# A change to a kernel

A Trainium2 kernel in Tile. Each change is traced through the code before it is run; then its result is given, and at the end why.

## The inputs

From the reference program:

~~~python
D_MODEL = 1024
BATCH = 1
SEQ = 2048
DEPTH = 2
N_A_LAYERS = DEPTH // 2
N_B_LAYERS = DEPTH - N_A_LAYERS
GLA_HEADS = 4
GLA_KEY_DIM = D_MODEL // 2
GLA_VAL_DIM = D_MODEL
GLA_HEAD_K = GLA_KEY_DIM // GLA_HEADS
GLA_HEAD_V = GLA_VAL_DIM // GLA_HEADS
GLA_GATE_RANK = 16
GLA_GATE_NORMALIZER = 16.0
GLA_CHUNK = 64
GLA_SPLITS = [GLA_KEY_DIM, 2 * GLA_KEY_DIM, 2 * GLA_KEY_DIM + GLA_VAL_DIM, 2 * GLA_KEY_DIM + 2 * GLA_VAL_DIM]
GLA_IN_DIM = 2 * GLA_KEY_DIM + 2 * GLA_VAL_DIM + GLA_GATE_RANK
SB_HEADS = 16
SB_HEAD_DIM = D_MODEL // SB_HEADS
SB_WIDTH = SB_HEADS * SB_HEAD_DIM
SB_QBLOCK = 128
RMS_EPS = 1e-6
kernel_name = 'yoco_gla_stickbreaking_adaln'
_first_inputs = setup_inputs
_narrow_inputs = setup_inputs
~~~

The reference program's inputs, by name, type and shape:

~~~text
x: float32 [1, 2048, 1024]
c: float32 [1, 1024]
norm_gain: float32 [2, 1024]
w_ada: float32 [2, 1024, 3072]
b_ada: float32 [2, 3072]
gla_w_in: float32 [1, 1024, 3088]
gla_w_gk2: float32 [1, 16, 512]
gla_b_gk: float32 [1, 512]
gla_o_gain: float32 [1, 256]
gla_w_out: float32 [1, 1024, 1024]
kv_gain: float32 [1024]
kv_w_ada: float32 [1024, 2048]
kv_b_ada: float32 [2048]
w_kv: float32 [1024, 2048]
sb_w_in: float32 [1, 1024, 2048]
sb_w_out: float32 [1, 1024, 1024]
final_gain: float32 [1024]
~~~

## The kernel

This version passes the check below.

~~~python
from contextlib import ExitStack
import numpy as np
import concourse.bass as bass
import concourse.tile as tile
from concourse import mybir
from concourse._compat import with_exitstack
F32 = mybir.dt.float32
F32R = mybir.dt.float32r
AF = mybir.ActivationFunctionType
ALU = mybir.AluOpType
PSUM = bass.MemoryType.PSUM
DRAM = bass.MemoryType.DRAM
P = 128
D = 1024
KT = D // P
SEQ = 2048
TG = 512
NG = SEQ // TG
GH = 4
GV = 256
SBP = 8
EPS = 1e-6
VECS = (("c", 8), ("b_ada", 48), ("norm_gain", 16), ("kv_b_ada", 16), ("kv_gain", 8),
        ("final_gain", 8), ("b_gk", 4), ("o_gain", 2))
GN = 16.0
QS = 128.0 ** -0.5
SCALE_B = 64.0 ** -0.5
@with_exitstack
def yoco_kernel(ctx: ExitStack, tc: tile.TileContext, I: dict, O: dict):
    nc = tc.nc
    cpool = ctx.enter_context(tc.tile_pool(name="cpool", bufs=1))
    act = ctx.enter_context(tc.tile_pool(name="act", bufs=12))
    wraw = ctx.enter_context(tc.tile_pool(name="wraw", bufs=3))
    wsp = ctx.enter_context(tc.tile_pool(name="wsp", bufs=10))
    m4 = ctx.enter_context(tc.tile_pool(name="m4", bufs=14))
    m2 = ctx.enter_context(tc.tile_pool(name="m2", bufs=22))
    pl = ctx.enter_context(tc.tile_pool(name="pl", bufs=4, space=PSUM))
    pz = ctx.enter_context(tc.tile_pool(name="pz", bufs=2, space=PSUM))
    pw = ctx.enter_context(tc.tile_pool(name="pw", bufs=2, space=PSUM))
    po = pl
    dram = ctx.enter_context(tc.tile_pool(name="dram", bufs=1, space=DRAM))
    def t2(name, dt=F32):
        return m2.tile([P, TG], dt, tag="m2", name=name)
    def t4(name, shape, dt=F32):
        return m4.tile(shape, dt, tag="m4", name=name)
    def tact(name):
        return act.tile([P, 2, TG], F32R, tag="act", name=name)
    def bank(pool, name):
        return pool.tile([P, 512], F32, tag=pool.name, name=name)
    ctx.enter_context(tc.manual_schedule(engines={mybir.EngineType.PE}))
    ident = cpool.tile([P, P], F32, tag="ident", name="ident")
    nc.gpsimd.memset(ident, 1.0)
    nc.gpsimd.affine_select(ident, ident, pattern=[[-1, P]], compare_op=ALU.is_equal,
                            fill=0.0, base=0, channel_multiplier=1)
    mean_d = cpool.tile([P, P], F32, tag="mean_d", name="mean_d")
    nc.vector.memset(mean_d, 1.0 / D)
    mean_v = cpool.tile([P, P], F32, tag="mean_v", name="mean_v")
    nc.vector.memset(mean_v, 1.0 / GV)
    ones = cpool.tile([P, 1], F32, tag="ones", name="ones")
    nc.vector.memset(ones, 1.0)
    epsc = cpool.tile([P, 1], F32, tag="epsc", name="epsc")
    nc.vector.memset(epsc, EPS)
    vecs = cpool.tile([P, sum(n for _, n in VECS)], F32, tag="vecs", name="vecs")
    nc.sync.dma_start(vecs, I["vecs"])
    off, V = 0, {}
    for name, n in VECS:
        V[name] = vecs[:, off:off + n]
        off += n
    c_col, b_ada, norm_gain = V["c"], V["b_ada"], V["norm_gain"]
    kv_b_ada, kv_gain, final_gain = V["kv_b_ada"], V["kv_gain"], V["final_gain"]
    b_gk, o_gain = V["b_gk"], V["o_gain"]
    s_col = cpool.tile([P, KT], F32, tag="s_col", name="s_col")
    nc.scalar.activation(s_col, c_col, AF.Sigmoid)
    nc.vector.tensor_tensor(s_col, s_col, c_col, op=ALU.mult)
    mods = {}
    def load_half(name, src, hf):
        raw = wraw.tile([P, 4, 256], F32, tag="wraw", name=f"wr_{name}_{hf}")
        nc.sync.dma_start(raw, src[:, 4 * hf:4 * hf + 4, :])
        hi = wsp.tile([P, 4, 256], F32R, tag="wsp", name=f"wh_{name}_{hf}")
        lo = wsp.tile([P, 4, 256], F32R, tag="wsp", name=f"wl_{name}_{hf}")
        return raw, hi, lo
    def load_split(name, src):
        out = []
        for hf in range(2):
            raw, hi, lo = load_half(name, src, hf)
            nc.scalar.activation(hi, raw, AF.Copy)
            nc.vector.tensor_tensor(lo, raw, hi.bitcast(F32), op=ALU.subtract)
            out += [(hi[:, j], lo[:, j]) for j in range(4)]
        return out
    def load_scaled(name, src, out, mod, acc):
        a, b = mod
        for hf in range(2):
            raw, hi, lo = load_half(name, src, hf)
            out += [(hi[:, j], lo[:, j]) for j in range(4)]
            for j in range(4):
                kt = 4 * hf + j
                s = a[:, kt:kt + 1]
                nc.scalar.activation(hi[:, j], raw[:, j], AF.Copy, scale=s)
                nc.vector.scalar_tensor_tensor(lo[:, j], raw[:, j], s, hi[:, j].bitcast(F32),
                                               op0=ALU.mult, op1=ALU.subtract)
                s = b[:, kt:kt + 1]
                if kt == 0:
                    nc.vector.tensor_scalar(acc, raw[:, j], s, None, op0=ALU.mult)
                else:
                    nc.vector.scalar_tensor_tensor(acc, raw[:, j], s, acc, op0=ALU.mult, op1=ALU.add)
                yield
    def mm3(out, w, blk, x, order=range(KT), first=True, last=True):
        end = len(order) - 1
        for i, kt in enumerate(order):
            hi, lo = w[kt]
            hi = hi[:, blk * P:(blk + 1) * P]
            lo = lo[:, blk * P:(blk + 1) * P]
            nc.tensor.matmul(out, hi, x[kt][0], start=first and i == 0, stop=False)
            nc.tensor.matmul(out, hi, x[kt][1], start=False, stop=False)
            nc.tensor.matmul(out, lo, x[kt][0], start=False, stop=last and i == end)
            yield
    def urgent():
        return tc.high_priority(offset=1000)
    def result(gen):
        while True:
            try:
                next(gen)
            except StopIteration as e:
                return e.value
    def run(gen):
        for _ in gen:
            pass
    def chain(*gens):
        for x in gens:
            yield from x
    def weave(main, *sides):
        for i, _ in enumerate(main):
            for gen, start, every in sides:
                if i >= start and (i - start) % every == 0:
                    next(gen, None)
    def sumsq_steps(name, xs):
        acc = t2(f"ss_{name}")
        for i, x in enumerate(xs):
            if i == 0:
                nc.scalar.activation(acc, x, AF.Square)
            else:
                s = t2(f"sq_{name}_{i}")
                nc.scalar.activation(s, x, AF.Square)
                nc.vector.tensor_tensor(acc, acc, s, op=ALU.add)
            yield
        return acc
    def rstd(name, sq, mean):
        ms = bank(po, f"ms_{name}")
        sq = sq if isinstance(sq, list) else [sq]
        for i, x in enumerate(sq):
            nc.tensor.matmul(ms, mean, x, start=i == 0, stop=i == len(sq) - 1)
        r = t2(f"r_{name}")
        q = t2(f"rq_{name}")
        nc.scalar.activation(r, ms, AF.Ln, bias=epsc)
        nc.scalar.activation(r, r, AF.Exp, scale=-0.5)
        nc.scalar.activation(q, r, AF.Square)
        nc.vector.scalar_tensor_tensor(q, ms, epsc, q, op0=ALU.add, op1=ALU.mult)
        nc.vector.tensor_scalar(q, q, -0.5, 1.5, op0=ALU.mult, op1=ALU.add)
        nc.vector.tensor_tensor(r, r, q, op=ALU.mult)
        return r
    def split(hi, lo, src):
        nc.scalar.activation(hi, src, AF.Copy)
        nc.vector.tensor_tensor(lo, src, hi.bitcast(F32), op=ALU.subtract)
        return hi, lo
    def ada_rows(name, w, j, pool):
        acc = t4(f"aa_{name}_{j}", [P, D])
        for kt in range(KT):
            raw = pool.tile([P, D], F32, tag=pool.name, name=f"wa_{name}_{j}_{kt}")
            nc.sync.dma_start(raw, w[kt * P:(kt + 1) * P, j * D:(j + 1) * D])
            s = s_col[:, kt:kt + 1]
            if kt == 0:
                nc.vector.tensor_scalar(acc, raw, s, None, op0=ALU.mult)
            else:
                nc.vector.scalar_tensor_tensor(acc, raw, s, acc, op0=ALU.mult, op1=ALU.add)
            yield
        return acc
    def ada_sum(pc, acc):
        for f in range(8):
            nc.tensor.matmul(pc[:, f:f + 1], acc[:, f * P:(f + 1) * P], ones, start=True, stop=True)
    def new_cond(name, n):
        mods[name] = cpool.tile([P, 8 * n], F32, tag=f"cond_{name}", name=f"cond_{name}")
        return mods[name]
    def ada(name, w, b, j0, n):
        cond = new_cond(name, n)
        for j in range(n):
            acc = yield from ada_rows(name, w, j0 + j, wraw)
            for _ in range(3):
                yield
            pc = bank(po, f"pc_{name}_{j}")
            ada_sum(pc, acc)
            nc.vector.tensor_tensor(cond[:, 8 * j:8 * j + 8], pc[:, 0:8],
                                    b[:, 8 * (j0 + j):8 * (j0 + j) + 8], op=ALU.add)
            yield
    def modulation(name, gain, cond):
        a = cpool.tile([P, KT], F32, tag=f"a_{name}", name=f"a_{name}")
        nc.vector.scalar_tensor_tensor(a, cond[:, 8:16], 1.0, gain, op0=ALU.add, op1=ALU.mult)
        return a, cond[:, 0:8]
    x1_d = [dram.tile([P, KT, TG], F32, tag=f"x1_{g}", name=f"x1_{g}") for g in range(NG)]
    xn_d = [dram.tile([P, KT, 2, TG], F32, tag=f"xn_{g}", name=f"xn_{g}") for g in range(NG)]
    og_d = [dram.tile([P, SBP, TG], F32, tag=f"og_{g}", name=f"og_{g}") for g in range(NG)]
    def load_x(g, i, name="x"):
        t = t4(f"{name}_{g}_{i}", [P, 2, TG])
        nc.sync.dma_start(t, I["x"][g][:, 2 * i:2 * i + 2, :])
        return [t[:, 0], t[:, 1]]
    def normed_in(T):
        r = rstd(f"x{T.g}", T.ss, mean_d)
        yield
        yield
        for i in range(4):
            xs = load_x(T.g, i, "xx")
            for j in range(2):
                modulate(T, 2 * i + j, xs[j], r)
                yield
    def modulate(T, kt, src, r):
        a, b = mods["l0m"]
        a, b = a[:, kt:kt + 1], b[:, kt:kt + 1]
        name = f"h_{T.g}_{kt}"
        h = tact(name) if kt < 4 else t4(name, [P, 2, TG], F32R)
        xn = t2(f"xn_{T.g}_{kt}")
        if r is not None:
            nc.vector.tensor_tensor(xn, src, r, op=ALU.mult)
            src = xn
        if r is None and kt % 2:
            nc.vector.tensor_scalar(xn, src, a, b, op0=ALU.mult, op1=ALU.add)
        else:
            nc.scalar.activation(xn, src, AF.Identity, bias=b, scale=a)
        T.hs.append(split(h[:, 0], h[:, 1], xn))
    def start():
        T = start_group(0)
        xs = sum((load_x(0, i) for i in range(4)), [])
        sq = []
        for kt in range(KT):
            sq.append(t2(f"sq_x0_{kt}"))
            nc.scalar.activation(sq[kt], xs[kt], AF.Square)
        r = rstd("x0", sq, mean_d)
        for kt in range(KT):
            eng = nc.gpsimd if kt % 2 else nc.vector
            eng.tensor_tensor(xs[kt], xs[kt], r, op=ALU.mult)
        w = I["w_ada"][0]
        accs = [None, None]
        accs[0] = yield from ada_rows("l0", w, 0, act)
        cond = new_cond("l0", 2)
        pc = bank(po, "pc_l0")
        rows = ada_rows("l0", w, 1, act)
        for _ in range(4):
            next(rows)
        ada_sum(pc[:, 0:8], accs[0])
        accs[1] = yield from rows
        ada_sum(pc[:, 8:16], accs[1])
        with urgent():
            nc.vector.tensor_tensor(cond, pc[:, 0:16], b_ada[:, 0:16], op=ALU.add)
            mods["l0m"] = modulation("l0", norm_gain[:, 0:8], cond)
        gate_weights()
        ahead.append(next(blocks))
        for kt in range(KT):
            modulate(T, kt, xs[kt], None)
        return T
    masks = cpool.tile([P, 2, TG], mybir.dt.bfloat16, tag="masks", name="masks")
    nc.gpsimd.memset(masks, 1.0)
    nc.gpsimd.memset(masks[:, 0].rearrange("p (c t) -> p c t", t=64)[:, :, 0:1], 0.0)
    nc.gpsimd.memset(masks[:, 1].rearrange("p (c t) -> p c t", t=128)[:, :, 0:1], 0.0)
    states = [t4(f"state{i}", [P, GH, GV]) for i in range(2)]
    nc.gpsimd.memset(states[0], 0.0)
    lrw = cpool.tile([P, KT, 32], F32R, tag="lrw", name="lrw")
    gk2 = cpool.tile([32, 512], F32, tag="gk2", name="gk2")
    def gate_weights():
        raw = m2.tile([P, KT, 16], F32, tag="m2", name="lrw_raw")
        nc.sync.dma_start(raw, I["w_lr"])
        nc.scalar.activation(lrw[:, :, 0:16], raw, AF.Copy)
        nc.vector.tensor_tensor(lrw[:, :, 16:32], raw, lrw[:, :, 0:16].bitcast(F32), op=ALU.subtract)
        nc.sync.dma_start(gk2[0:16], I["w_gk2"])
        nc.sync.dma_start(gk2[16:32], I["w_gk2"])
    def gate_low_rank(T):
        pr = bank(po, f"plr_{T.g}")
        for kt in range(KT):
            nc.tensor.matmul(pr[0:32], lrw[:, kt], T.hs[kt][0], start=kt == 0, stop=False)
            nc.tensor.matmul(pr[0:32], lrw[:, kt], T.hs[kt][1], start=False, stop=kt == KT - 1)
        T.lr = t2(f"lr_{T.g}")
        with urgent():
            nc.vector.tensor_copy(T.lr[0:32], pr[0:32])
    def gate(T, h):
        n = f"{T.g}_{h}"
        u = bank(po, f"u_{n}")
        nc.tensor.matmul(u, gk2[:, h * P:(h + 1) * P], T.lr[0:32], start=True, stop=True)
        bg = b_gk[:, h:h + 1]
        gk = t2(f"gk_{n}")
        e = t2(f"e_{n}")
        nc.vector.tensor_scalar(gk, u, bg, 0.0, op0=ALU.add, op1=ALU.min)
        nc.scalar.activation(e, u, AF.Abs, bias=bg)
        nc.scalar.activation(e, e, AF.Exp, scale=-1.0)
        nc.scalar.activation(e, e, AF.Ln, bias=1.0)
        nc.vector.tensor_tensor(gk, gk, e, op=ALU.subtract)
        b64 = e
        b128 = t2(f"b128_{n}")
        b64c = b64.rearrange("p (c t) -> p c t", t=64)
        b128c = b128.rearrange("p (c t) -> p c t", t=128)
        nc.vector.tensor_tensor_scan(b64, masks[:, 0], gk, 0.0, ALU.mult, ALU.add)
        nc.vector.tensor_tensor_scan(b128, masks[:, 1], gk, 0.0, ALU.mult, ALU.add)
        bl = m2.tile([P, 8], F32, tag="bl", name=f"bl_{n}", bufs=2)
        nc.vector.tensor_scalar(bl[:, 0:4], b128c[:, :, 127], 1.0 / GN, None, op0=ALU.mult)
        nc.vector.tensor_scalar(bl[:, 4:8], b64c[:, 0::2, 63], 1.0 / GN, None, op0=ALU.mult)
        G = Piece()
        G.ke, G.kf, G.kn, G.qe, G.qf = gk, t2(f"kf_{n}"), t2(f"kn_{n}"), b64, b128
        nc.scalar.activation(G.ke, b64, AF.Exp, scale=-1.0 / GN)
        for s in range(4):
            nc.scalar.activation(G.kf[:, s * P:(s + 1) * P], b128[:, s * P:(s + 1) * P], AF.Exp,
                                 bias=bl[:, s:s + 1], scale=-1.0 / GN)
            nc.scalar.activation(G.kn[:, s * 64:(s + 1) * 64], b64c[:, 2 * s, :], AF.Exp,
                                 bias=bl[:, 4 + s:5 + s], scale=-1.0 / GN)
        nc.scalar.activation(G.qe, b64, AF.Exp, scale=1.0 / GN)
        nc.scalar.activation(G.qf, b128, AF.Exp, scale=1.0 / GN)
        G.dec = m2.tile([P, 4], F32, tag="dec", name=f"dec_{n}", bufs=3)
        nc.scalar.activation(G.dec, bl[:, 0:4], AF.Exp)
        T.G[h] = G
    def qkv(T, h):
        n = f"{T.g}_{h}"
        wv = next_weight()
        v = t4(f"v_{n}", [P, 4, GV])
        for half in range(2):
            pv = bank(pl, f"pv_{n}_{half}")
            for s in range(2):
                tb = 2 * half + s
                o = pv[:, s * GV:(s + 1) * GV]
                for kt in range(KT):
                    hi, lo = wv[kt]
                    xh = T.hs[kt][0][:, tb * P:(tb + 1) * P]
                    xl = T.hs[kt][1][:, tb * P:(tb + 1) * P]
                    nc.tensor.matmul(o, xh, hi, start=kt == 0, stop=False)
                    nc.tensor.matmul(o, xh, lo, start=False, stop=False)
                    nc.tensor.matmul(o, xl, hi, start=False, stop=kt == KT - 1)
                    if kt % 2:
                        yield
            with urgent():
                nc.scalar.activation(v[:, 2 * half:2 * half + 2], pv, AF.Copy)
        wkq = next_weight()
        G = T.G[h]
        G.v = v
        pk = bank(pl, f"pk_{n}")
        yield from mm3(pk, wkq, 0, T.hs)
        with urgent():
            nc.vector.tensor_tensor(G.ke, pk, G.ke, op=ALU.mult)
            kn = G.kn[:, 0:256].rearrange("p (c t) -> p c t", t=64)
            nc.vector.tensor_tensor(kn, pk.rearrange("p (c t) -> p c t", t=64)[:, 0::2, :], kn, op=ALU.mult)
            nc.vector.tensor_tensor(G.kf, pk, G.kf, op=ALU.mult)
        pq = bank(pl, f"pq_{n}")
        yield from mm3(pq, wkq, 1, T.hs)
        with urgent():
            nc.vector.scalar_tensor_tensor(G.qe, pq, QS, G.qe, op0=ALU.mult, op1=ALU.mult)
            nc.vector.scalar_tensor_tensor(G.qf, pq, QS, G.qf, op0=ALU.mult, op1=ALU.mult)
    def gla(T, h):
        n = f"{T.g}_{h}"
        G = T.G.pop(h)
        psc = bank(pw, f"psc_{n}")
        for s in range(4):
            c0 = s * P
            nc.tensor.matmul(psc[:, c0:c0 + P], G.ke[:, c0:c0 + P], G.qe[:, c0:c0 + P], start=True, stop=True)
            nc.tensor.matmul(psc[0:64, c0 + 64:c0 + P], G.kn[:, s * 64:(s + 1) * 64],
                             G.qe[:, c0 + 64:c0 + P], start=True, stop=True)
            yield
        sc = t2(f"sc_{n}")
        with urgent():
            nc.scalar.activation(sc, psc, AF.Copy)
        sc3 = sc.rearrange("p (c t) -> p c t", t=P)
        nc.gpsimd.affine_select(sc3, sc3, pattern=[[0, 4], [1, P]], compare_op=ALU.is_ge,
                                fill=0.0, base=0, channel_multiplier=-1)
        pkt = bank(pw, f"pkt_{n}")
        for s in range(4):
            nc.tensor.transpose(pkt[:, s * P:(s + 1) * P], G.kf[:, s * P:(s + 1) * P], ident)
        kft = t2(f"kft_{n}")
        with urgent():
            nc.vector.tensor_copy(kft, pkt)
        for _ in range(T.gap):
            yield
        pos = [bank(pz, f"po_{n}_{v2}") for v2 in range(2)]
        old, new = states[T.g % 2][:, h], states[(T.g + 1) % 2][:, h]
        part = t4(f"st_{n}", [P, 3, GV])
        st = [old] + [part[:, i] for i in range(3)] + [new]
        for s in range(4):
            cols = slice(s * P, (s + 1) * P)
            for v2 in range(2):
                nc.tensor.matmul(pos[v2][:, cols], G.v[:, s, v2 * P:(v2 + 1) * P], sc[:, cols],
                                 start=s == 0, stop=False)
            if s % 2 == 0:
                pst = bank(pw, f"pst_{n}_{s}")
            inc = pst[:, (s % 2) * GV:(s % 2 + 1) * GV]
            nc.tensor.matmul(inc, kft[:, cols], G.v[:, s], start=True, stop=True)
            with urgent():
                nc.vector.scalar_tensor_tensor(st[s + 1], st[s], G.dec[:, s:s + 1], inc,
                                               op0=ALU.mult, op1=ALU.add)
            yield
        for _ in range(T.gap - 2):
            yield
        for s in range(4):
            cols = slice(s * P, (s + 1) * P)
            for v2 in range(2):
                nc.tensor.matmul(pos[v2][:, cols], st[s][:, v2 * P:(v2 + 1) * P], G.qf[:, cols],
                                 start=False, stop=s == 3)
            yield
        with urgent():
            ss = result(sumsq_steps(f"o{n}", pos))
        for _ in range(T.gap - 2):
            yield
        r = rstd(f"o{n}", ss, mean_v)
        on = t4(f"on_{n}", [P, 2, TG])
        for v2 in range(2):
            nc.vector.scalar_tensor_tensor(on[:, v2], pos[v2], o_gain[:, v2:v2 + 1], r,
                                           op0=ALU.mult, op1=ALU.mult)
        T.on[h] = on
        yield
    def out_gate(T, h):
        n = f"{T.g}_{h}"
        wg = next_weight()
        for v2 in range(2):
            pg = bank(pl, f"pg_{n}_{v2}")
            yield from mm3(pg, wg, v2, T.hs)
            sg = t2(f"sg_{n}_{v2}")
            nc.scalar.activation(sg, pg, AF.Sigmoid)
            nc.vector.tensor_tensor(sg, pg, sg, op=ALU.mult)
            T.sg[h, v2] = sg
    def gated(T, h):
        on = T.on.pop(h)
        for v2 in range(2):
            sg = T.sg.pop((h, v2))
            nc.vector.tensor_tensor(sg, on[:, v2], sg, op=ALU.mult)
            og = tact(f"og_{T.g}_{h}_{v2}")
            T.og.append(split(og[:, 0], og[:, 1], sg))
    def out_proj(T):
        g = T.g
        gt = mods["g0"]
        T.x1 = []
        for fp in range(4):
            w = next_weight()
            x1 = t4(f"x1_{g}_{fp}", [P, 2, TG])
            nc.sync.dma_start(x1, I["x"][g][:, 2 * fp:2 * fp + 2, :])
            py = [bank(pl, f"py_{g}_{2 * fp + j}") for j in range(2)]
            for hf in range(2) if fp == 0 else ():
                for j in range(2):
                    yield from mm3(py[j], w, j, T.og, range(4 * hf, 4 * hf + 4), hf == 0, hf == 1)
            for j in range(2):
                f = 2 * fp + j
                if fp:
                    yield from mm3(py[j], w, j, T.og)
                nc.vector.scalar_tensor_tensor(x1[:, j], py[j], gt[:, f:f + 1], x1[:, j],
                                               op0=ALU.mult, op1=ALU.add)
                T.x1.append(x1[:, j])
            nc.sync.dma_start(x1_d[g][:, 2 * fp:2 * fp + 2, :], x1)
    def normed_out(T):
        g = T.g
        ss = yield from sumsq_steps(f"y{g}", T.x1)
        for _ in range(10):
            yield
        r = rstd(f"y{g}", ss, mean_d)
        for f in range(KT):
            nc.vector.tensor_tensor(T.x1[f], T.x1[f], r, op=ALU.mult)
            xn = tact(f"x1n_{g}_{f}")
            split(xn[:, 0], xn[:, 1], T.x1[f])
            nc.sync.dma_start(xn_d[g][:, f], xn.bitcast(F32))
            yield
    class Piece:
        pass
    def start_group(g):
        T = Piece()
        T.g, T.hs, T.G, T.on, T.sg, T.og = g, [], {}, {}, {}, []
        T.gap = 8
        return T
    def squares_in(T):
        T.ss = yield from sumsq_steps(f"x{T.g}", (x for i in range(4) for x in load_x(T.g, i)))
    def call(f, *a):
        f(*a)
        yield
    def weight_blocks():
        for g in range(NG):
            seq = [("v", 0), ("kq", 0), ("v", 1), ("kq", 1), ("v", 2), ("kq", 2), ("g", 0),
                   ("v", 3), ("kq", 3), ("g", 1), ("g", 2), ("g", 3)] + [("out0", i) for i in range(4)]
            for kind, i in seq:
                yield load_split(f"{kind}{g}_{i}", I["w_" + kind][i])
    blocks = weight_blocks()
    ahead = []
    def next_weight():
        if not ahead:
            ahead.append(next(blocks))
        w = ahead.pop()
        n = next(blocks, None)
        if n is not None:
            ahead.append(n)
        return w
    sides = []
    def spawn(gen, delay=0, every=1):
        sides.append([gen, delay, every])
        return gen
    def play(main):
        for _ in main:
            for f in list(sides):
                if f[1] > 0:
                    f[1] -= 1
                else:
                    f[1] = f[2] - 1
                    try:
                        next(f[0])
                    except StopIteration:
                        sides.remove(f)
    def heads(T):
        for h in range(GH):
            while T.ready <= h:
                yield
            yield from gla(T, h)
    def gates(T):
        for h in range(GH):
            while h not in T.on or (h, 1) not in T.sg:
                yield
            gated(T, h)
            yield
    def is_ready(T):
        T.ready += 1
        yield
    def layer0():
        T = result(start())
        after = iter(())
        slow = ada("g0", I["w_ada"][0], b_ada, 2, 1)
        for g in range(NG):
            gate_low_rank(T)
            T.ready = 0
            spawn(slow, 3, 8)
            spawn(call(gate, T, 0), 1)
            spawn(after, 6, 2)
            mix, gat = spawn(heads(T)), spawn(gates(T))
            N = start_group(g + 1) if g + 1 < NG else None
            for h, g_h in ((0, ()), (1, ()), (2, (0,)), (3, (1, 2, 3))):
                if h + 1 < GH:
                    spawn(call(gate, T, h + 1), 20)
                yield from qkv(T, h)
                spawn(is_ready(T), 5)
                for i in g_h:
                    if i == 2 and N:
                        spawn(squares_in(N), 2, 2)
                    yield from out_gate(T, i)
            run(mix)
            run(gat)
            into = normed_in(N) if N else prepare_pair(0)
            spawn(into, 4, 5 if N else 4)
            yield from out_proj(T)
            run(into)
            run(slow)
            after = normed_out(T)
            if g == 0:
                slow = ada("kv", I["kv_w_ada"], kv_b_ada, 0, 2)
            if g == 1:
                mods["kvm"] = modulation("kv", kv_gain, mods["kv"])
                slow = ada("l1", I["w_ada"][1], b_ada[:, 24:48], 0, 3)
            if g == 2:
                mods["l1m"] = modulation("l1", norm_gain[:, 8:16], mods["l1"])
                mods["g1"] = mods["l1"][:, 16:24]
            T = N
        last.append(after)
    A, B = slice(0, 64), slice(64, 128)
    def new_weights(p):
        W = Piece()
        W.acc = t2(f"wacc_{p}").rearrange("p (i f) -> p i f", i=2)
        W.w, W.bias = {}, [None, None]
        return W
    def pair_weights(p, W, i):
        which, m = (("w_kv", "kvm"), ("w_qg", "l1m"))[i]
        W.w[which] = []
        return load_scaled(f"{which}{p}", I[which][p], W.w[which], mods[m], W.acc[:, i])
    def pair_bias(p, W, i):
        if W.bias[i] is None:
            pb = bank(pl, f"pb_{p}_{i}")
            W.bias[i] = m2.tile([P, 2], F32, tag="wbias", name=f"wbias_{p}_{i}", bufs=4)
            for j in range(2):
                nc.tensor.matmul(pb[:, j:j + 1], W.acc[:, i, j * P:(j + 1) * P], ones,
                                 start=True, stop=True)
            nc.vector.tensor_copy(W.bias[i], pb[:, 0:2])
        return W.bias[i][:, 0:1], W.bias[i][:, 1:2]
    LIN_STEPS = 4 * KT + 1
    def pair_linear(p, g, W, Ls):
        L = Piece()
        prev = Ls[g - 1] if g else None
        Ls.append(L)
        xs = []
        for kt in range(KT):
            x = tact(f"xb_{p}_{g}_{kt}")
            nc.sync.dma_start(x.bitcast(F32), xn_d[g][:, kt])
            xs.append((x[:, 0], x[:, 1]))
        n = f"{p}_{g}"
        pv = bank(pl, f"lv_{n}")
        yield from mm3(pv, W.w["w_kv"], 1, xs)
        bk, bv = pair_bias(p, W, 0)
        vt = t2(f"vt_{n}")
        nc.scalar.activation(vt, pv, AF.Identity, bias=bv)
        L.last = m2.tile([P, 1], F32, tag="vlast", name=f"vl_{n}", bufs=2)
        nc.gpsimd.tensor_copy(L.last, vt[:, TG - 1:TG])
        dv = t2(f"dv_{n}")
        nc.vector.tensor_tensor(dv[:, 1:], vt[:, 1:], vt[:, 0:TG - 1], op=ALU.subtract)
        if prev is None:
            nc.gpsimd.tensor_copy(dv[:, 0:1], vt[:, 0:1])
        else:
            nc.gpsimd.tensor_tensor(dv[:, 0:1], vt[:, 0:1], prev.last, op=ALU.subtract)
        pk = bank(pl, f"lk_{n}")
        yield from mm3(pk, W.w["w_kv"], 0, xs)
        L.k = t4(f"k_{n}", [P, 2, TG], F32R)
        nc.scalar.activation(L.k[A, 0], pk[A], AF.Identity, bias=bk[A])
        nc.scalar.activation(L.k[B, 1], pk[B], AF.Identity, bias=bk[B])
        nc.vector.scalar_tensor_tensor(L.k[B, 0], pk[A], bk[A], L.k[A, 0].bitcast(F32),
                                       op0=ALU.add, op1=ALU.subtract)
        nc.vector.scalar_tensor_tensor(L.k[A, 1], pk[B], bk[B], L.k[B, 1].bitcast(F32),
                                       op0=ALU.add, op1=ALU.subtract)
        pq = bank(pl, f"lq_{n}")
        yield from mm3(pq, W.w["w_qg"], 0, xs)
        bq, bgt = pair_bias(p, W, 1)
        L.q = t4(f"q_{n}", [P, 2, TG], F32R)
        L.ql = t2(f"ql_{n}", F32R)
        nc.scalar.activation(L.q[A, 0], pq[A], AF.Identity, bias=bq[A])
        nc.scalar.activation(L.q[B, 1], pq[B], AF.Identity, bias=bq[B])
        nc.gpsimd.dma_start(L.q[B, 0].bitcast(F32), L.q[A, 0].bitcast(F32))
        nc.gpsimd.dma_start(L.q[A, 1].bitcast(F32), L.q[B, 1].bitcast(F32))
        nc.vector.scalar_tensor_tensor(L.ql[A], pq[A], bq[A], L.q[A, 0].bitcast(F32),
                                       op0=ALU.add, op1=ALU.subtract)
        nc.vector.scalar_tensor_tensor(L.ql[B], pq[B], bq[B], L.q[B, 1].bitcast(F32),
                                       op0=ALU.add, op1=ALU.subtract)
        pg = bank(pl, f"lg_{n}")
        for i, _ in enumerate(mm3(pg, W.w["w_qg"], 1, xs)):
            yield
            if i == 5:
                pd = bank(pl, f"pd_{n}")
                for s in range(4):
                    nc.tensor.transpose(pd[:, s * P:(s + 1) * P], dv[:, s * P:(s + 1) * P], ident)
                L.v = t4(f"v2_{n}", [P, 4, 2, 2, 64], F32R)
                pd4 = pd.rearrange("p (s h d) -> p s h d", s=4, h=2)
                nc.scalar.activation(L.v[:, :, :, 0], pd4, AF.Copy)
                nc.vector.tensor_tensor(L.v[:, :, :, 1], pd4, L.v[:, :, :, 0].bitcast(F32), op=ALU.subtract)
        L.g = t2(f"g_{n}")
        nc.scalar.activation(L.g, pg, AF.Sigmoid, bias=bgt)
        nc.vector.scalar_tensor_tensor(L.g, pg, bgt, L.g, op0=ALU.add, op1=ALU.mult)
    class Unit:
        def __init__(self, p, g, h, c, Ls, before):
            self.p, self.g, self.h, self.c = p, g, h, c
            self.Ls, self.before = Ls, before
            self.diag = c == g
            self.n = f"{p}_{g}_{h}_{c}"
            self.S, self.split = [], []
        def scores(self, tb):
            L, h, diag = self.Ls[self.g], self.h, self.diag
            k = self.Ls[self.c].k
            mine = slice(64 * h, 64 * h + 64)
            w = (tb + 1) * P if diag else TG
            tcol = slice(tb * P, (tb + 1) * P)
            z = bank(pz, f"z_{self.n}_{tb}")[:, 0:w]
            nc.tensor.matmul(z, L.q[:, h, tcol], k[:, h, 0:w], start=True, stop=False)
            nc.tensor.matmul(z, L.ql[mine, tcol], k[mine, h, 0:w], start=False, stop=True)
            s_ = t2(f"S_{self.n}_{tb}")
            s = s_[:, 0:w]
            nc.scalar.activation(s, z, AF.Sigmoid, scale=SCALE_B)
            nc.scalar.activation(z, z, AF.Sigmoid, scale=-SCALE_B)
            if diag:
                nc.gpsimd.affine_select(s[:, w - P:], s[:, w - P:], pattern=[[-1, P]],
                                        compare_op=ALU.is_gt, fill=0.0, base=0, channel_multiplier=1)
            nc.vector.tensor_tensor_scan(s[:, ::-1], z[:, ::-1], s[:, ::-1],
                                         0.0 if diag else self.before.S[tb][:, 0:1], ALU.mult, ALU.add)
            self.S.append(s_)
        def turn(self, sb):
            t0 = sb if self.diag else 0
            pt = bank(pw, f"pt_{self.n}_{sb}")
            for tb in range(t0, 4):
                nc.tensor.transpose(pt[:, tb * P:(tb + 1) * P], self.S[tb][:, sb * P:(sb + 1) * P], ident)
            hi = t2(f"sh_{self.n}_{sb}", F32R)[:, t0 * P:]
            lo = t2(f"sl_{self.n}_{sb}", F32R)[:, t0 * P:]
            nc.scalar.activation(hi, pt[:, t0 * P:], AF.Copy)
            nc.vector.tensor_tensor(lo, pt[:, t0 * P:], hi.bitcast(F32), op=ALU.subtract)
            self.split.append((hi, lo))
        def values(self, sb):
            if self.diag and sb == 0:
                self.o = bank(po, f"o_{self.n}")
            elif sb == 0:
                self.o = self.before.o
            t0 = sb if self.diag else 0
            o = self.o[:, t0 * P:]
            v = self.Ls[self.c].v[:, sb, self.h].rearrange("p a d -> p (a d)")
            hi, lo = self.split[sb]
            nc.tensor.matmul(o, v, hi, start=self.diag and sb == 0, stop=False)
            nc.tensor.matmul(o, v, lo, start=False, stop=self.c == 0 and sb == 3)
            if self.c == 0 and sb == 3:
                self.finish()
        def finish(self):
            p, g, h = self.p, self.g, self.h
            L = self.Ls[g]
            mine = slice(64 * h, 64 * h + 64)
            other = slice(64 - 64 * h, 128 - 64 * h)
            if h == 0:
                L.o = t2(f"oB_{p}_{g}")
            tmp = t2(f"ot_{p}_{g}_{h}")
            nc.scalar.activation(tmp[mine], self.o[other], AF.Copy)
            nc.vector.tensor_tensor(L.o[mine], self.o[mine], tmp[mine], op=ALU.add)
            if h == 1:
                nc.vector.tensor_tensor(L.o, L.o, L.g, op=ALU.mult)
                if p < SBP - 1:
                    nc.sync.dma_start(og_d[g][:, p], L.o)
                else:
                    last_ogs[g][p] = split(t2(f"ogh_{g}", F32R), t2(f"ogl_{g}", F32R), L.o)
    FINAL_STEPS = 9 * KT + 11 + SBP - 1
    last_ogs = {g: {} for g in range(NG)}
    def final_inputs(g):
        for i in range(SBP - 1):
            og = tact(f"ogs_{g}_{i}")
            raw = og[:, 1].bitcast(F32)
            nc.sync.dma_start(raw, og_d[g][:, i, :])
            last_ogs[g][i] = split(og[:, 0], og[:, 1], raw)
            yield
    def final(g):
        gt = mods["g1"]
        ogs = last_ogs[g]
        x2s = []
        ahead = [load_split(f"f{g}_0", I["w_out1"][0])]
        for fp in range(4):
            w = ahead.pop()
            if fp < 3:
                ahead.append(load_split(f"f{g}_{fp + 1}", I["w_out1"][fp + 1]))
            x2 = t4(f"x2_{g}_{fp}", [P, 2, TG])
            nc.sync.dma_start(x2, x1_d[g][:, 2 * fp:2 * fp + 2, :])
            pys = [bank(pl, f"pf_{g}_{2 * fp + j}") for j in range(2)]
            for hf in range(2):
                for j in range(2):
                    yield from mm3(pys[j], w, j, ogs, range(4 * hf, 4 * hf + 4), hf == 0, hf == 1)
            for j in range(2):
                f = 2 * fp + j
                nc.vector.scalar_tensor_tensor(x2[:, j], pys[j], gt[:, f:f + 1], x2[:, j],
                                               op0=ALU.mult, op1=ALU.add)
                x2s.append(x2[:, j])
        ss = yield from sumsq_steps(f"f{g}", x2s)
        for _ in range(10 if g < NG - 1 else 0):
            yield
        r = rstd(f"f{g}", ss, mean_d)
        for f in range(KT):
            nc.vector.scalar_tensor_tensor(x2s[f], x2s[f], final_gain[:, f:f + 1], r,
                                           op0=ALU.mult, op1=ALU.mult)
            nc.sync.dma_start(O["y"][g][:, f, :], x2s[f])
    LAG_T, LAG_V = 4 + 1, 1
    Ws = {}
    def prepare_pair(p):
        Ws[p] = new_weights(p)
        for i in range(2):
            yield from pair_weights(p, Ws[p], i)
    def layer1(after):
        Ls = {p: [] for p in range(SBP)}
        weave(pair_linear(0, 0, Ws[0], Ls[0]), (after, 2, 4))
        turns, values = [], []
        final_all = chain(*[f(g) for g in range(NG - 1) for f in (final_inputs, final)])
        def step(gens, at):
            for f in gens:
                gen, n, f0, f1 = f[:4]
                want = min(n, int(n * (at - f0) / (f1 - f0) + 1e-6))
                while f[4] < want:
                    next(gen, None)
                    f[4] += 1
        for p in range(SBP):
            for g in range(NG):
                units = []
                for h in range(2):
                    before = None
                    for c in range(g, -1, -1):
                        before = Unit(p, g, h, c, Ls[p], before)
                        units.append(before)
                fill = [[after, 26, 0, 1, 0]] if p == 0 and g < 2 else []
                if p == SBP - 1 and g:
                    if g == 1:
                        fill.append([chain(*[pair_linear(p, i, Ws[p], Ls[p]) for i in (2, 3)]),
                                     2 * LIN_STEPS, 0, 1, 0])
                    else:
                        at = (LAG_T + LAG_V + 2) / (4 * len(units))
                        fill.append([final_all, FINAL_STEPS * (1.3 if g == 2 else 1.7), at, 1, 0])
                elif g + 1 < NG:
                    fill.append([pair_linear(p, g + 1, Ws[p], Ls[p]), LIN_STEPS, 0, 1, 0])
                elif p + 1 < SBP:
                    fill.append([pair_weights(p + 1, Ws[p + 1], 1), KT, 0, 0.4, 0])
                    fill.append([pair_linear(p + 1, 0, Ws[p + 1], Ls[p + 1]), LIN_STEPS, 0, 1, 0])
                if g == 2 and p + 1 < SBP:
                    Ws[p + 1] = new_weights(p + 1)
                    fill.append([pair_weights(p + 1, Ws[p + 1], 0), KT, 0.5, 1, 0])
                steps = [(u, j) for u in units for j in range(4)]
                for i, (u, j) in enumerate(steps):
                    u.scores(j)
                    turns.append((u, j))
                    step(fill, (i + 0.5) / len(steps))
                    if len(values) > LAG_V:
                        v = values.pop(0)
                        v[0].values(v[1])
                    step(fill, (i + 1) / len(steps))
                    if len(turns) > LAG_T:
                        t = turns.pop(0)
                        t[0].turn(t[1])
                        values.append(t)
                for f in fill:
                    if f[0] is not final_all and (f[0] is not after or g):
                        run(f[0])
        while turns or values:
            if turns:
                t = turns.pop(0)
                t[0].turn(t[1])
                values.append(t)
            if len(values) > (LAG_V if turns else 0):
                v = values.pop(0)
                v[0].values(v[1])
        run(final_all)
        run(chain(final_inputs(NG - 1), final(NG - 1)))
    last = []
    play(layer0())
    layer1(last[0])
def _col(a):
    a = np.asarray(a).reshape(-1)
    return np.ascontiguousarray(a.reshape(-1, P).T)
def _blocks(w, n):
    w = np.asarray(w)
    return np.ascontiguousarray(w.reshape(KT, P, w.shape[1] // n, n).transpose(2, 1, 0, 3))
def _pair(a, b, n=P):
    return np.ascontiguousarray(np.concatenate([_blocks(a, n), _blocks(b, n)], axis=3))
def layout(inp):
    inp = {k: np.asarray(v) for k, v in inp.items()}
    wi = inp["gla_w_in"][0]
    kd = 512
    return {
        "x": np.ascontiguousarray(inp["x"][0].reshape(NG, TG, KT, P).transpose(0, 3, 2, 1)),
        "vecs": np.concatenate([_col(inp[{"b_gk": "gla_b_gk", "o_gain": "gla_o_gain"}.get(name, name)])
                                for name, _ in VECS], axis=1),
        "w_ada": inp["w_ada"],
        "kv_w_ada": inp["kv_w_ada"],
        "w_kq": _pair(wi[:, kd:2 * kd], wi[:, 0:kd]),
        "w_v": _blocks(wi[:, 2 * kd:2 * kd + D], 256),
        "w_g": _blocks(wi[:, 2 * kd + D:2 * kd + 2 * D], 256),
        "w_lr": _blocks(wi[:, 2 * kd + 2 * D:], 16)[0],
        "w_gk2": inp["gla_w_gk2"][0],
        "w_out0": _blocks(inp["gla_w_out"][0], 256),
        "w_kv": _pair(inp["w_kv"][:, :D], inp["w_kv"][:, D:]),
        "w_qg": _pair(inp["sb_w_in"][0][:, :D], inp["sb_w_in"][0][:, D:]),
        "w_out1": _blocks(inp["sb_w_out"][0], 256),
    }
def kernel(**inputs):
    import concourse.bacc as _bacc
    from concourse.bass_utils import run_bass_kernel_spmd as _run
    nc = _bacc.Bacc("TRN2", target_bir_lowering=False, num_devices=1)
    arrays, I = {}, {}
    for name, a in layout(inputs).items():
        arrays[f"in_{name}_dram"] = a = np.ascontiguousarray(a)
        I[name] = nc.dram_tensor(f"in_{name}_dram", a.shape, mybir.dt.from_np(a.dtype), kind="ExternalInput").ap()
    O = {"y": nc.dram_tensor("out_y_dram", (NG, P, KT, TG), F32, kind="ExternalOutput").ap()}
    with tile.TileContext(nc) as tc:
        yoco_kernel(tc, I, O)
    r = _run(nc, [arrays], core_ids=[0])
    y = r.results[0]["out_y_dram"]
    return np.ascontiguousarray(y.transpose(0, 3, 2, 1).reshape(1, SEQ, D))
~~~

## The check

Each version is built for the chip and then run in the instruction-level simulator with its race detector on. The run must end, and the outputs must be finite and agree with the reference within bounds. A version can fail by a data race, a semaphore race, a deadlock, NaN or inf, wrong values, a read of memory that it has not written, or a refusal by the build. The simulator fills memory that was never written with NaN and refuses most reads of bytes that still belong to an earlier tile. Tile gives a tile its slot at its first write; tiles of one tag take their slots in the order in which the code first writes them, while other ready work may be reordered; a deadlock over slots is found when the kernel is built. The race detector takes semaphore waits and drains, with what follows from them, as order. Queue order serves between TensorE's matmuls and transposes, except in the row-tile case below; on another engine it does not order a compute instruction's write after an earlier compute instruction's read, whatever the distance. It also counts as data races, when nothing orders them, two engines on one PSUM bank and 32-partition quadrant, reads included; two matmuls from different row tiles of one tiling mode into one bank and quadrant; and two Pool instructions in which different Q7 cores both read or both write the same 16 partitions, the cores being counted from each operand's start partition. A wait on an engine's compute instruction covers its earlier compute instructions. Most reads of SBUF or PSUM bytes last written under another tensor's name are refused, padding included.

## Change 1, to the kernel above

~~~diff
--- before.py
+++ after.py
@@ -32,8 +32,8 @@
     act = ctx.enter_context(tc.tile_pool(name="act", bufs=12))
     wraw = ctx.enter_context(tc.tile_pool(name="wraw", bufs=3))
     wsp = ctx.enter_context(tc.tile_pool(name="wsp", bufs=10))
-    m4 = ctx.enter_context(tc.tile_pool(name="m4", bufs=14))
-    m2 = ctx.enter_context(tc.tile_pool(name="m2", bufs=22))
+    m4 = ctx.enter_context(tc.tile_pool(name="m4", bufs=15))
+    m2 = ctx.enter_context(tc.tile_pool(name="m2", bufs=20))
     pl = ctx.enter_context(tc.tile_pool(name="pl", bufs=4, space=PSUM))
     pz = ctx.enter_context(tc.tile_pool(name="pz", bufs=2, space=PSUM))
     pw = ctx.enter_context(tc.tile_pool(name="pw", bufs=2, space=PSUM))
@@ -608,15 +608,16 @@
         yield from mm3(pq, W.w["w_qg"], 0, xs)
         bq, bgt = pair_bias(p, W, 1)
         L.q = t4(f"q_{n}", [P, 2, TG], F32R)
-        L.ql = t2(f"ql_{n}", F32R)
+        L.ql = t4(f"ql_{n}", [P, 2, TG], F32R)
         nc.scalar.activation(L.q[A, 0], pq[A], AF.Identity, bias=bq[A])
         nc.scalar.activation(L.q[B, 1], pq[B], AF.Identity, bias=bq[B])
-        nc.gpsimd.dma_start(L.q[B, 0].bitcast(F32), L.q[A, 0].bitcast(F32))
-        nc.gpsimd.dma_start(L.q[A, 1].bitcast(F32), L.q[B, 1].bitcast(F32))
-        nc.vector.scalar_tensor_tensor(L.ql[A], pq[A], bq[A], L.q[A, 0].bitcast(F32),
+        nc.vector.scalar_tensor_tensor(L.ql[A, 0], pq[A], bq[A], L.q[A, 0].bitcast(F32),
                                        op0=ALU.add, op1=ALU.subtract)
-        nc.vector.scalar_tensor_tensor(L.ql[B], pq[B], bq[B], L.q[B, 1].bitcast(F32),
+        nc.vector.scalar_tensor_tensor(L.ql[B, 1], pq[B], bq[B], L.q[B, 1].bitcast(F32),
                                        op0=ALU.add, op1=ALU.subtract)
+        for x in L.q, L.ql:
+            nc.gpsimd.dma_start(x[B, 0].bitcast(F32), x[A, 0].bitcast(F32))
+            nc.gpsimd.dma_start(x[A, 1].bitcast(F32), x[B, 1].bitcast(F32))
         pg = bank(pl, f"lg_{n}")
         for i, _ in enumerate(mm3(pg, W.w["w_qg"], 1, xs)):
             yield
@@ -641,12 +642,11 @@
         def scores(self, tb):
             L, h, diag = self.Ls[self.g], self.h, self.diag
             k = self.Ls[self.c].k
-            mine = slice(64 * h, 64 * h + 64)
             w = (tb + 1) * P if diag else TG
             tcol = slice(tb * P, (tb + 1) * P)
             z = bank(pz, f"z_{self.n}_{tb}")[:, 0:w]
             nc.tensor.matmul(z, L.q[:, h, tcol], k[:, h, 0:w], start=True, stop=False)
-            nc.tensor.matmul(z, L.ql[mine, tcol], k[mine, h, 0:w], start=False, stop=True)
+            nc.tensor.matmul(z, L.ql[:, h, tcol], k[:, h, 0:w], start=False, stop=True)
             s_ = t2(f"S_{self.n}_{tb}")
             s = s_[:, 0:w]
             nc.scalar.activation(s, z, AF.Sigmoid, scale=SCALE_B)
~~~

### Trace

1. The hunks, in order.
 - Pools: `m4` goes from 14 to 15 slots and `m2` from 22 to 20.
 - `pair_linear`: `L.ql` moves from tag `m2` (`[P, TG]`) to tag `m4` (`[P, 2, TG]`). The low parts are written to `L.ql[A, 0]` and `L.ql[B, 1]`. The two `nc.gpsimd.dma_start` copies now run in a loop over `L.q, L.ql`, after the vector writes.
 - `scores`: `mine` is dropped, and the second matmul reads `L.ql[:, h, tcol]` against `k[:, h, 0:w]` on 128 rows.

2. Space. An `m4` slot holds 2*512*4 = 4096 bytes per partition and an `m2` slot 2048. The change is +4096 - 2*2048 = 0, so there is no growth.

3. Does the wider contraction keep the values? For h = 0, `L.k[A, 0]` holds rounded k and `L.k[B, 0]` holds its remainder. `L.ql[A, 0]` holds the remainder of q, copied to `L.ql[B, 0]`. The second product becomes q_lo*k_hi + q_lo*k_lo, which adds a tiny correct term. For h = 1, `L.k[B, 1]` is the rounded part, `L.k[A, 1]` the remainder, and `L.ql[A, 1]` is copied from `L.ql[B, 1]`. Both give q·k. Values close.

4. Are all bytes of `ql` written before the read? Column 0: A by VectorE, B by DMA. Column 1: B by VectorE, A by DMA. The four quarters are covered under the name `ql_{n}`. Tile tracks the DMA's read after the vector write, and the matmul's read after the DMA. The Trainium skill's page on DMA makes casts SWDGE-only; these copies are issued from GpSimd and both sides are bitcast to F32, so nothing is cast. They move 64 partitions of contiguous rows. Closed.

5. Is the new vector output legal? `L.ql[B, 1]` starts at partition 64. Its inputs are `pq[B]` in PSUM, `bq[B]` and `L.q[B, 1]` in SBUF, also at 64. There is one PSUM tensor. Both matmuls into `z` now span all rows, so they share one row tile and TensorE order serves. Closed.

6. Does `m2` at 20 hold layer 0, where no `ql` was ever live? The test is the peak of live tiles in code order. `qkv` takes 32 steps, so `gate(T, 2)` fires about step 52. There `lr` is 1, head 0 inside `gla` holds about qf, sc, kft (3), heads 1 and 2 hold 5 each, and `normed_out` of the previous group holds up to 2. That is about 16. Late in the group the count is lower: `qf`, `sc`, `kft`, the norm's four, up to four `sg` and two squares. This fits 20. In layer 1 the tag loses the two or three live `ql` tiles along with the two slots. No shortage is shown.

7. What does `m4` hold now? Each group of a pair keeps `L.k` and `L.v` until the pair ends, because later groups visit every c. `L.q` and `L.ql` live until that group's last `scores`.
 - p < 7, g = 3: k0..k3 and v0..v3 are 8, q3 and ql3 are 2, and the next pair's k, q, ql, v of group 0 are 4. Total 14.
 - p = 7, g = 1: 8 for k and v after `pair_linear` for 2 and 3, plus q1, q2, q3 and ql1, ql2, ql3. Total 14.
 - p = 0, g = 0: two groups' four tiles plus four `x1` tiles of the last `normed_out`. Total 12.
 All fit 15.

8. p = 7, g = 2 is left. There `final_all` is the filler, and `final(0)` takes `x2 = t4(f"x2_{g}_{fp}", [P, 2, TG])` four times. All four stay until the output DMAs after `rstd`, since `x2s` is read there. Live: k0..k3 and v0..v3 = 8 (all needed in g = 3), q2, ql2, q3, ql3 = 4, x2 = 4. Total 16 against 15 slots. Before the change it was 8 + 2 + 4 = 14, exactly the old `bufs`.

9. Does the 16th truly coincide with the other 15? `len(units)` is 6, so there are 24 steps and `at = (5 + 1 + 2) / 24` = 1/3. The filler's count is 90*1.3 = 117 over the last two thirds of the group. `final_inputs(0)` yields 7 times. Each `fp` yields 16 times, so `x2_0_3` is taken on the 56th `next`, at about 0.652 of the group, i near 15. The units for h = 1 run at i = 12..23, and `scores` of i = 23 still reads `L.q[:, 1]` and `L.ql[:, 1]` of group 2. So q2 and ql2 are live, and x2_0_0..2 occupy the other three slots.

10. Could the DMA into `x2_0_3` simply wait? The matmuls of fp = 3 do not read it, so TensorE can pass them. The readers are `nc.vector.scalar_tensor_tensor(x2[:, j], pys[j], ...)`, then `sumsq_steps`, which needs `x2s[6]` and `x2s[7]`, then `rstd`. The first statement of `rstd` on TensorE is `nc.tensor.matmul(ms, mean, x, ...)` with the sum of squares as `x`.

11. Where does that matmul stand on TensorE? Before it come 7 + 64 + 8 + 10 = 89 yields (the pause is 10 because g = 0 < NG - 1), so it is issued on the 90th `next`. `want` is 87 at 20/24 (end of i = 19) and 91 at 20.5/24 (middle of i = 20). It is therefore placed after `scores` of i = 20 and before those of i = 21, 22, 23.

12. Can TensorE run the later scores first? `tc.manual_schedule(engines={mybir.EngineType.PE})` fixes TensorE to the code's order. So the `ms` matmul waits for the sum, the sum for `x2_0_3`, and `x2_0_3` for a slot. The slots sit with k and v (released in g = 3), q3 and ql3 (g = 3), q2 and ql2 (after `scores` at i = 23) and x2_0_0..2 (after this very `rstd`). Every release stands behind the blocked matmul. Reordering on other engines cannot free a slot. The cycle closes.

13. Could an older tile give up a slot? `states` and all layer 0 tiles are done before p = 7, g = 2, as are pair 6's tiles and q0, q1, ql0, ql1. They are already counted as free, so nothing remains.

14. Weighing. The arithmetic, the copies and the `m2` count hold. The slot shortage in `m4` (16 live, 15 slots) at pair 7, group 2 does not depend on the schedule, because TensorE's order is fixed and one tag's tiles take slots in code order. It is met when the kernel is built. The forecast is a deadlock over `m4` slots: `x2_0_3` waits for q2 or ql2, whose last reader is queued behind the norm that needs `x2_0_3`.

Verdict before the run: it deadlocks (chance of passing: 4 in 100).

### Result

The version deadlocked.

~~~text
DeadlockException: Deadlock detected!
Tile x2_0_3_24426 (needed by I-24427, InstDMACopy from kernel.py::718) is waiting for a slot of tag 'm4' of pool 'm4' (bufs=15); all of that tag's slots are held by k_7_0_22638, k_7_1_23159, k_7_2_23461, k_7_3_23742, q_7_2_23524, q_7_3_23808, ql_7_2_23525, ql_7_3_23809, v2_7_0_22961, v2_7_1_23287, v2_7_2_23586, v2_7_3_23879, x2_0_0_24126, x2_0_1_24228, x2_0_2_24332.
Tile ogs_2_5_25385 (needed by I-25386, InstDMACopy from kernel.py::705) is waiting for a slot of tag 'act' of pool 'act' (bufs=12); all of that tag's slots are held by ogs_1_0_24619, ogs_1_1_24623, ogs_1_2_24629, ogs_1_3_24633, ogs_1_4_24637, ogs_1_5_24641, ogs_1_6_24658, ogs_2_0_25346, ogs_2_1_25350, ogs_2_2_25371, ogs_2_3_25375, ogs_2_4_25379.
Tile wh_f1_2_1_24784 (needed by I-24786, InstActivation from kernel.py::86) is waiting for a slot of tag 'wsp' of pool 'wsp' (bufs=10); all of that tag's slots are held by wh_f1_0_0_24664, wh_f1_0_1_24670, wh_f1_1_0_24676, wh_f1_1_1_24682, wh_f1_2_0_24778, wl_f1_0_0_24665, wl_f1_0_1_24671, wl_f1_1_0_24677, wl_f1_1_1_24683, wl_f1_2_0_24779.
Tile wr_f2_0_0_25393 (needed by I-25394, InstDMACopy from kernel.py::78) is waiting for a slot of tag 'wraw' of pool 'wraw' (bufs=3); all of that tag's slots are held by wr_f1_2_1_24782, wr_f1_3_0_25031, wr_f1_3_1_25037.
If the tiles on a line above must be live at the same time, raise bufs= for their tag or give some of them another tag.
  line 844, in kernel: with tile.TileContext(nc) as tc:
~~~

## Trying a fix

Steps 8 to 12 already found this: `x2_0_3` waits for a slot of tag `m4`, whose 15 slots hold four k, four v2, q and ql of groups 2 and 3, and `x2_0_0` to `x2_0_2`. The repair tried here takes one tile out of `m4` without more SBUF; tag `act` has equal slots to spare.

~~~diff
--- before.py
+++ after.py
@@ -715,5 +715,8 @@
             if fp < 3:
                 ahead.append(load_split(f"f{g}_{fp + 1}", I["w_out1"][fp + 1]))
-            x2 = t4(f"x2_{g}_{fp}", [P, 2, TG])
+            if fp < 3:
+                x2 = t4(f"x2_{g}_{fp}", [P, 2, TG])
+            else:
+                x2 = act.tile([P, 2, TG], F32, tag="act", name=f"x2_{g}_{fp}")
             nc.sync.dma_start(x2, x1_d[g][:, 2 * fp:2 * fp + 2, :])
             pys = [bank(pl, f"pf_{g}_{2 * fp + j}") for j in range(2)]
~~~

At pair 7, group 2, `m4` now holds 12 + 3 = 15 tiles. In `act`, seven `ogs` tiles and `x2_0_3` make 8 of 12; later `ogs` tiles wait for `fp` = 3 matmuls that precede them on TensorE. Space is unchanged. The remaining risk is `m2` at 20 in pair 7, where a count of six S, four split, the gates, outputs and norm tiles gives about 19. That leaves little room, but no cycle is seen. Chance of passing: 88 in 100.

The patched version passed the check.

The run confirms that the fault is cured and that `m2` at 20 suffices for this build. It was the simulator's run, not a chip's, and no run isolates the count of "about 19". The full change is kept. The patch gives up an `act` slot per `final` group that could hold `ogs` tiles ahead. Another slice's `x2`, or all four, would fit there too: seven `ogs` and four make 11 of 12.

## Why change 1 failed

The deciding rule, from the code and the message: tiles that are live together must not outnumber their tag's slots when every release stands behind the waiting tile. `manual_schedule` makes code order binding on TensorE. Before the change, ql lay in tag `m2`, so the `m4` peak was 14 for `bufs=14`. The change added two live ql tiles to that peak and only one slot.

On a chip. The build stops while the instructions are being ordered, so no program exists and nothing reaches a chip.

The trace in hindsight. The forecast was right. Step 8 decided it, and steps 9 to 12 showed why waiting cannot end; their counts hold when recounted. One clause of step 6 is false: layer 1 does not always lose two or three live `ql` tiles, since in pair 7, group 3, only that group's `ql` is live, and two `m2` slots are given up against one tile.

The message settles steps 8 and 13: no older tile is among its holders. Step 6's peak of "about 16" in `m2` stays an estimate, but its conclusion holds: the patched version keeps `bufs=20` and passes. That version also keeps the wider product, the four copies and the vector writes of steps 3 to 5, so its pass bears them out within the check's bounds.

To carry over. When a change moves a tile to another tag, count that tag's live tiles at every point where phases overlap, here the last pair's scores beside `final`. If the count exceeds `bufs`, check whether some slot can be released without the waiting tile. It deadlocks when every release stands behind that tile, here through an engine's fixed order.
